# A change to a kernel

A Trainium2 kernel in raw Bass for eight cores. Each change is traced through the code before it is run; then its result is given, and at the end why.

## The inputs

From the reference program:

~~~python
D_MODEL = 1024
BATCH = 4
SEQ = 8192
DEPTH = 1
HEAD_DIM = 64
A_Q_HEADS = 8
A_KV_HEADS = 2
A_HALF_WINDOW = 128
B_HEADS = 8
B_PATTERNS = ((128, 1), (512, 4), (2048, 16))
D_FF = 2816
ROPE_THETA = 10000.0
NORM_EPS = 1e-6
FFN_RES_WEIGHT = 0.5
A_Q_W = A_Q_HEADS * HEAD_DIM
A_KV_W = A_KV_HEADS * HEAD_DIM
B_W = B_HEADS * HEAD_DIM
IN_W = A_Q_W + 2 * A_KV_W + 3 * B_W
MIX_W = A_Q_W + B_W
def setup_inputs(seed: int = 0) -> dict:
    key = jax.random.key(seed)
    ks = jax.random.split(key, 16)
    f32 = jnp.float32
    nrm = lambda k, shape, scale: jax.random.normal(k, shape, f32) * scale
    gain = lambda k: 1.0 + 0.02 * jax.random.normal(k, (DEPTH, D_MODEL), f32)
    x = jax.random.normal(ks[0], (BATCH, SEQ, D_MODEL), f32)
    offsets = jax.random.randint(ks[1], (BATCH, 1), 0, 4096, dtype=jnp.int32)
    positions = (jnp.arange(SEQ, dtype=jnp.int32)[None, :] + offsets).astype(jnp.int32)
    return {
        "x": x,
        "positions": positions,
        "norm_ffn1": gain(ks[2]),
        "w_gate1": nrm(ks[3], (DEPTH, D_MODEL, D_FF), D_MODEL ** -0.5),
        "w_up1": nrm(ks[4], (DEPTH, D_MODEL, D_FF), D_MODEL ** -0.5),
        "w_down1": nrm(ks[5], (DEPTH, D_FF, D_MODEL), D_FF ** -0.5),
        "norm_mix": gain(ks[6]),
        "w_in": nrm(ks[7], (DEPTH, D_MODEL, IN_W), D_MODEL ** -0.5),
        "a_sink": nrm(ks[8], (DEPTH, A_Q_HEADS), 0.5),
        "w_out": nrm(ks[9], (DEPTH, MIX_W, D_MODEL), MIX_W ** -0.5),
        "norm_ffn2": gain(ks[10]),
        "w_gate2": nrm(ks[11], (DEPTH, D_MODEL, D_FF), D_MODEL ** -0.5),
        "w_up2": nrm(ks[12], (DEPTH, D_MODEL, D_FF), D_MODEL ** -0.5),
        "w_down2": nrm(ks[13], (DEPTH, D_FF, D_MODEL), D_FF ** -0.5),
        "norm_final": 1.0 + 0.02 * jax.random.normal(ks[14], (D_MODEL,), f32),
    }
~~~

## The kernel

This version passes the check below. Parts that the changes do not touch are left out, as marked.

~~~python
import contextlib
import math
import numpy as np
import concourse.bass as bass
import concourse.mybir as mybir
from concourse.bass_utils import run_bass_kernel_spmd
F32 = mybir.dt.float32
BF16 = mybir.dt.bfloat16
I32 = mybir.dt.int32
ALU = mybir.AluOpType
AF = mybir.ActivationFunctionType
P = 128
DM = 1024
DFF = 2816
NFC = 22
# ... lines 16 to 19 left out
LOC = 5120
TT = 512
EPS = 1e-6
INW = 2304
# ... lines 24 to 54 left out
def piece(kind, k, q, col, n, kn, blk, outs):
    return dict(kind=kind, k=k, q=q, col=col, n=n, kn=kn, blk=blk, outs=outs)
def batches_b(hf):
# ... lines 58 to 60 left out
    def d1(jj, col, left, right, kn=P):
# ... lines 62 to 65 left out
        if left and right:
            dims = [[q_at(ma + 8) - q_at(ma), 2], [32, 16], [1, 8]]
        else:
            dims = [[32, 16], [1, 8]]
# ... lines 70 to 75 left out
        t0 = -64 + 128 * j if kn == P else 0
        return piece("d1", (t0 - kt0, 1), (q_at(ma) - q_at(qm0), dims), col, n, kn, jj, outs)
    def d4(b, jj, col, left, right, kn=P):
# ... lines 79 to 81 left out
        k0 = 4 * (-64 + 128 * j) + b if kn == P else b
        qd = [[512, 2], [1, P]] if left and right else [[1, P]]
        od = [[32, 2], [P, 4], [1, 32]] if left and right else [[P, 4], [1, 32]]
        return piece("d4", (k0 - kt0, 4), (tl * 512 + b * P, qd), col, n, kn, 17 + 5 * b + jj, [(col, [[1, n]], b, tl * 32, od)])
    def d16(a, b, which, col, kn=P):
        r = 4 * a + b
        m0 = {"L": (64, 192)[hf], "R": (-64, 64)[hf]}[which]
        t0 = 16 * m0 + r if kn == P else r
        blk = 37 + 2 * r + (1 if which == "L" else 0)
        return piece("d16", (t0 - kt0, 16), (b * P + a * 32, [[512, 4], [1, 32]]), col, P, kn, blk, [(col, [[1, P]], b, a * P, [[1, P]])])
    def batch(pieces, kn, masks):
        res.append(dict(pieces=pieces, kn=kn, n=sum(p["n"] for p in pieces), masks=masks))
    for g in range(4):
        ps = [d1(4 * g + i + 1, 256 * i, 1, 1) for i in range(4 if g < 3 else 3)]
        masks = [(0, "LR1", [[0, len(ps)], [1, 256]])]
        if g == 3:
            ps.append(d1(16, 768, 1, 0))
            if hf:
                ps.append(d1(0, 896, 0, 1))
                masks = [(0, "LR1", [[0, 4], [1, 256]])]
            else:
                masks.append((768, "LR1", [[1, P]]))
        batch(ps, P, masks)
    if hf == 0:
        batch([d1(0, 0, 0, 1, 64)] + [d4(b, 0, P + P * b, 0, 1, 64) for b in range(4)], 64,
              [(0, "H1", [[1, P]]), (P, "H4", [[0, 4], [1, P]])])
    for b in range(4):
        ps = [d4(b, jj, 256 * (jj - 1), 1, 1) for jj in (1, 2, 3)] + [d4(b, 4, 768, 1, 0)]
        if hf:
            batch(ps + [d4(b, 0, 896, 0, 1)], P, [(0, "LR4", [[0, 4], [1, 256]])])
        else:
            batch(ps, P, [(0, "LR4", [[0, 3], [1, 256]]), (768, "LR4", [[1, P]])])
    rs = [(a, b) for b in range(4) for a in range(4)]
    if hf:
        for g in range(4):
            ps = []
            for i, (a, b) in enumerate(rs[4 * g:4 * g + 4]):
                ps += [d16(a, b, "L", 256 * i), d16(a, b, "R", 256 * i + P)]
            batch(ps, P, [(0, "LR16", [[0, 4], [1, 256]])])
    else:
        for g in range(2):
            batch([d16(a, b, "L", P * i) for i, (a, b) in enumerate(rs[8 * g:8 * g + 8])], P, [(0, "LR16", [[0, 8], [1, P]])])
        for g in range(2):
            batch([d16(a, b, "R", P * i, 64) for i, (a, b) in enumerate(rs[8 * g:8 * g + 8])], 64, [(0, "H16", [[0, 8], [1, P]])])
    return res
def batches_a(T):
    def pc(j, col, lo, hi):
        ni = hi - lo + 1
# ... lines 130 to 145 stand in the diff
    MASK_AT[_name] = NMASK
    NMASK += _n
def attention_table():
    supers = [dict(kind="B", hf=0, c=h // 2, odd=h % 2, ld=h // 2) for h in range(8)]
    supers += [dict(kind="A", hf=hf, c=c, odd=o, ld=4 + c) for c in range(4) for o in range(2) for hf in range(2)]
    supers += [dict(kind="B", hf=1, c=h // 2, odd=h % 2, ld=8 + h // 2) for h in range(8)]
    batches = []
    ld_end = {}
    for si, su in enumerate(supers):
        su["i"] = si
        if su["kind"] == "B":
# ... lines 157 to 172 left out
        su["end"] = len(batches)
        ld_end[su["ld"]] = len(batches)
    return supers, batches, ld_end
def build_program():
    nc = bass.Bass("TRN2", target_bir_lowering=False)
    def din(name, shape, dt=F32):
        return nc.dram_tensor(name, shape, dt, kind="ExternalInput")
# ... lines 180 to 183 left out
    mask_d = din("masks", [P, NMASK])
# ... lines 185 to 195 left out
    out_d = nc.dram_tensor("out", [OWN, DM], F32, kind="ExternalOutput")
    x1_d = nc.dram_tensor("x1s", [LOC, DM], F32, kind="Internal")
    qk_d = nc.dram_tensor("qks", [NCH, P, LOC], BF16, kind="Internal")
    v_d = nc.dram_tensor("vs", [LOC, VROW], BF16, kind="Internal")
    cat_d = nc.dram_tensor("cats", [32, P, 8, P], BF16, kind="Internal")
    cs_d = nc.dram_tensor("ropes", [3, 32, LOC], F32, kind="Internal")
    rt_d = nc.dram_tensor("rope_tables", [2, P, LOC], F32, kind="Internal")
    rden_d = nc.dram_tensor("rdens", [32, 2048], F32, kind="Internal")
    winb_d = nc.dram_tensor("w_in_b", [DM, INW], BF16, kind="Internal")
    woutb_d = nc.dram_tensor("w_out_b", [DM, DM], BF16, kind="Internal")
    wg2b_d = nc.dram_tensor("w_gate2_b", [DM, DFF], BF16, kind="Internal")
    wu2b_d = nc.dram_tensor("w_up2_b", [DM, DFF], BF16, kind="Internal")
    wd2b_d = nc.dram_tensor("w_down2_b", [DFF, DM], BF16, kind="Internal")
    SUPERS, BATCHES, LD_END = attention_table()
    with contextlib.ExitStack() as stack:
        big32 = stack.enter_context(nc.sbuf_tensor("big", [P, ROW32], F32))
# ... lines 212 to 215 left out
        def A32(off, dims, p0=0, n=P):
            return bass.AP(big32, p0 * ROW32 + off // 4, [[ROW32, n]] + [list(d) for d in dims])
        def A16(off, dims, p0=0, n=P):
            return bass.AP(big16, p0 * ROW16 + off // 2, [[ROW16, n]] + [list(d) for d in dims])
        def AI(off, dims, p0=0, n=P):
            return bass.AP(bigi, p0 * ROW32 + off // 4, [[ROW32, n]] + [list(d) for d in dims])
        def PS32(bank, dims, off=0, p0=0, n=P):
            return bass.AP(ps32, p0 * 4096 + bank * 512 + off, [[4096, n]] + [list(d) for d in dims])
        def PS16(bank, dims, off=0, p0=0, n=P):
            return bass.AP(ps16, p0 * 8192 + bank * 1024 + off, [[8192, n]] + [list(d) for d in dims])
        def DR(t, off, dims):
            return bass.AP(t, off, [list(d) for d in dims])
        def sem(name):
            return stack.enter_context(nc.semaphore(name))
# ... lines 230 to 236 left out
        def ffn_layout(tag, arena, wdr, gain_k, src_d, dst_d, n_tiles, final, weights=None):
# ... lines 238 to 251 left out
            F.junk = arena.get(DM * 2)
            F.gain = arena.get(DM * 4)
            F.fgain = arena.get(DM * 4) if final else None
            F.end = arena.off
# ... lines 256 to 286 left out
        def pool_ffn_weights(e, F):
            for g in range(4):
                for (w_d, o_w) in ((F.wdr[0], F.wg), (F.wdr[1], F.wu)):
                    e.dma_start(out=A16(o_w + g * 704 * 2, [[DFF, NDC], [1, 704]]),
                                in_=DR(w_d, g * 704, [[DFF, P], [P * DFF, NDC], [1, 704]])).then_inc(F.s_w[g], 16)
            e.wait_ge(r_st, 48)
            for hf in range(2):
                e.dma_start(out=A16(F.wd + hf * 11 * DM * 2, [[DM, 11], [1, DM]]),
                            in_=DR(F.wdr[2], hf * 11 * P * DM, [[DM, P], [P * DM, 11], [1, DM]])).then_inc(F.s_wd, 16)
        def ffn_transposes(e, F, k):
# ... lines 297 to 299 left out
            for dc in range(NDC):
                ins = e.transpose(out=PS16(7, [[1, P]], off=dc * P), in_=A16(F.h[k % 2] + dc * P * 2, [[1, P]]),
                                  identity=ident)
            ins.then_inc(F.s_tr, 1)
        def ffn_stats(e, F, k):
# ... lines 305 to 308 left out
            e.activation(out=A16(F.h[k % 2], [[1, DM]]), in_=A32(F.xn[k % 2], [[1, DM]]), func=AF.Square, scale=1.0 / 32.0,
                         accum_out=ss).then_inc(F.s_sq, 1)
            e.wait_ge(F.s_sq, k + 1)
            e.activation(out=ss, in_=ss, func=AF.Sqrt, bias=EPS, scale=1.0).then_inc(F.s_rt, 1)
# ... lines 313 to 326 left out
        def ffn_load_gain(e, F):
            e.dma_start(out=A32(F.gain, [[1, DM]]), in_=DR(gains_d, F.gk * DM, [[0, P], [1, DM]])).then_inc(F.s_gain, 16)
            if F.final:
                e.dma_start(out=A32(F.fgain, [[1, DM]]), in_=DR(gains_d, 3 * DM, [[0, P], [1, DM]])).then_inc(F.s_gain, 16)
        def ffn_load_xn(e, F, k):
# ... lines 332 to 335 left out
            e.dma_start(out=A32(F.xn[k % 2], [[1, DM]]),
                        in_=DR(F.src, k * P * DM, [[DM, P], [1, DM]])).then_inc(F.s_xn[k % 2], 16)
        def pe_ffn(e, F, tail=None):
            for i in range(F.n):
                hT = F.hT[i % 2]
                e.wait_ge(F.s_hT, 4 * i + 4)
                for f in range(NFC):
# ... lines 343 to 348 left out
                    for dc in range(NDC):
                        ins = e.matmul(out=PS32(f % 2, [[1, TT]]), lhsT=A16(F.wg + (dc * DFF + f * P) * 2, [[1, P]]),
                                       rhs=A16(hT + dc * TT * 2, [[1, TT]]), start=(dc == 0), stop=(dc == NDC - 1))
                    ins.then_inc(F.s_g, 1)
                    if n >= 2:
                        e.wait_ge(F.s_a, n - 1)
                    for dc in range(NDC):
                        ins = e.matmul(out=PS32(2 + f % 2, [[1, TT]]), lhsT=A16(F.wu + (dc * DFF + f * P) * 2, [[1, P]]),
                                       rhs=A16(hT + dc * TT * 2, [[1, TT]]), start=(dc == 0), stop=(dc == NDC - 1))
                    ins.then_inc(F.s_u, 1)
# ... lines 359 to 364 left out
                for s in range(4):
                    for hf in range(2):
# ... lines 367 to 369 left out
                        for f in range(NFC):
                            ins = e.matmul(out=PS32(4 + m % 3, [[1, 512]]),
# ... lines 372 to 374 left out
                        ins.then_inc(F.s_d, 1)
                    if tail is not None and i == F.n - 1:
                        tail(s)
        def act_ffn(e, F):
            for i in range(F.n):
                for f in range(NFC):
# ... lines 381 to 384 left out
                    e.activation(out=A32(F.sg, [[1, TT]]), in_=PS32(f % 2, [[1, TT]]), func=AF.Silu).then_inc(F.s_sg, 1)
# ... lines 386 to 391 left out
                if F.final:
                    for s in range(4):
# ... lines 394 to 396 left out
                        e.activation(out=A16(F.junk, [[1, DM]]), in_=A32(F.xr[k % 2], [[1, DM]]), func=AF.Square,
                                     scale=1.0 / 32.0, accum_out=ss).then_inc(F.s_fsq, 1)
                        e.wait_ge(F.s_fsq, k + 1)
                        e.activation(out=ss, in_=ss, func=AF.Sqrt, bias=EPS, scale=1.0).then_inc(F.s_frt, 1)
        def dve_ffn(e, F, tail=None):
            for i in range(F.n):
                for f in range(NFC):
# ... lines 404 to 406 left out
                    e.tensor_tensor(out=A16(F.act + f * TT * 2, [[1, TT]]), in0=A32(F.sg, [[1, TT]]),
                                    in1=PS32(2 + f % 2, [[1, TT]]), op=ALU.mult).then_inc(F.s_a, 1)
# ... lines 409 to 411 left out
                for s in range(4):
# ... lines 413 to 415 left out
                    for hf in range(2):
                        m = 2 * k + hf
                        e.wait_ge(F.s_d, m + 1)
                        xh = A32(xr + hf * 2048, [[1, 512]])
# ... lines 420 to 443 left out
        def sp_ffn(e, F, tail=None, third=None):
            for i in range(F.n):
# ... lines 446 to 449 left out
                for s in range(4):
# ... lines 451 to 455 left out
                    e.dma_start(out=A32(F.xr[k % 2], [[1, DM]]),
                                in_=DR(F.src, k * P * DM, [[DM, P], [1, DM]])).then_inc(F.s_xr[k % 2], 16)
# ... lines 458 to 466 left out
        def dve_rope(e):
            cnt = [0]
            def step(ins):
                cnt[0] += 1
                ins.then_inc(r_ang, 1)
# ... lines 472 to 497 left out
        def act_rope(e):
            fl = lambda o: A32(o, [[1, RN]])
            e.wait_ge(r_ang, 9)
            e.activation(out=fl(R_SIN), in_=fl(R_U), func=AF.Sin, bias=0.0, scale=1.0).then_inc(r_sin, 1)
            e.activation(out=fl(R_NSIN), in_=fl(R_U), func=AF.Sin, bias=0.0, scale=-1.0).then_inc(r_sin, 1)
            e.wait_ge(r_ang, 16)
            e.activation(out=fl(R_COS), in_=fl(R_U), func=AF.Sin, bias=math.pi / 2, scale=1.0).then_inc(r_sin, 1)
# ... lines 505 to 507 left out
        def sp_rope_out(e):
            for i, (o, need) in enumerate(((R_COS, 3), (R_NSIN, 2), (R_SIN, 2))):
                e.wait_ge(r_sin, need)
                e.dma_start(out=DR(cs_d, i * 32 * LOC, [[RN, 4], [LOC, 32], [1, RN]]), in_=A32(o, [[1, RN]])).then_inc(r_st, 16)
        r_rep = sem("rope_spread")
        def sp_rope_spread(e):
            e.wait_ge(r_st, 48)
            for q in range(8):
                j, f = q // 2 % 2, q % 2
                for i, row in ((0, 16 * j), (1, (2 - f) * 32 + 16 * j)):
                    e.dma_start(out=DR(rt_d, (i * P + 16 * q) * LOC, [[LOC, 16], [1, LOC]]),
                                in_=DR(cs_d, row * LOC, [[LOC, 16], [1, LOC]])).then_inc(r_rep, 16)
# ... lines 520 to 527 left out
        pc = Arena(F1.end)
# ... lines 529 to 536 left out
        def pool_casts(e):
            def load(p):
                w, wb, cols, dc, c0, wd, g, s = PIECES[p]
                e.dma_start(out=A32(o_pcf, [[1, wd]]), in_=DR(w, dc * P * cols + c0, [[cols, P], [1, wd]])).then_inc(c_ld, 16)
            def during(i):
# ... lines 542 to 546 left out
                for j in range(NSLOT):
                    n = NSLOT * (i - 1) + j
                    e.wait_ge(F1.s_a, i * NFC + 2 * j + 1)
                    if n < len(PIECES):
# ... lines 551 to 559 left out
                        e.dma_start(out=DR(wb, dc * P * cols + c0, [[cols, P], [1, wd]]), in_=A16(o_pcb, [[1, wd]])).then_inc(s, 16)
                        if n + 1 < len(PIECES):
                            load(n + 1)
                    if n % 3 == 2:
                        w, wb, r, s = CASTS[n // 3]
                        e.dma_start(out=DR(wb, r * P * DM, [[DM, P], [1, DM]]),
                                    in_=DR(w, r * P * DM, [[DM, P], [1, DM]])).then_inc(s, 16)
# ... lines 567 to 625 left out
        def pe_p_transposes(e, k):
# ... lines 627 to 629 left out
            for dc in range(NDC):
                ins = e.transpose(out=PS16(7, [[1, P]], off=dc * P), in_=A16(o_hb[k % 2] + dc * P * 2, [[1, P]]),
                                  identity=ident)
            ins.then_inc(p_tr, 1)
        def pe_proj(e):
            e.wait_ge(p_win, 32)
            for T in range(NT1):
                hT = o_hT2[T % 2]
                e.wait_ge(p_hT, 4 * T + 4)
                for i, ch in enumerate(CHUNKS[T]):
# ... lines 640 to 642 left out
                    for dc in range(NDC):
                        ins = e.matmul(out=PS32(n % 4, [[1, TT]]), lhsT=A16(o_win + (dc * INW + ch * P) * 2, [[1, P]]),
                                       rhs=A16(hT + dc * TT * 2, [[1, TT]]), start=(dc == 0), stop=(dc == NDC - 1))
                    ins.then_inc(p_mm, 1)
                    if i in tr_at(T):
                        pe_p_transposes(e, 4 * (T + 1) + tr_at(T)[i])
                    if i in v_at(T):
# ... lines 650 to 653 left out
                        for dc in range(NDC):
                            ins = e.matmul(out=PS32(4 + v % 2, [[1, 512]]), lhsT=A16(hT + (dc * TT + s * P) * 2, [[1, P]]),
                                           rhs=A16(o_win + (dc * INW + NCH * P) * 2, [[1, 512]]),
                                           start=(dc == 0), stop=(dc == NDC - 1))
                        ins.then_inc(p_vm, 1)
                        if v < NVA:
                            if v:
                                e.wait_ge(p_va, v)
                            for dc in range(NDC):
                                ins = e.matmul(out=PS32(6, [[1, P]]), lhsT=A16(hT + (dc * TT + s * P) * 2, [[1, P]]),
                                               rhs=A16(o_win + (dc * INW + NCH * P + 512) * 2, [[1, P]]),
                                               start=(dc == 0), stop=(dc == NDC - 1))
                            ins.then_inc(p_vam, 1)
        def act_proj(e):
            def stats(k):
# ... lines 669 to 672 left out
                e.activation(out=A16(o_hb[k % 2], [[1, DM]]), in_=A32(o_xa[k % 4], [[1, DM]]), func=AF.Square,
                             scale=1.0 / 32.0, accum_out=ss).then_inc(p_sq, 1)
                e.wait_ge(p_sq, k + 1)
                e.activation(out=ss, in_=ss, func=AF.Sqrt, bias=EPS, scale=1.0).then_inc(p_rt, 1)
            def norm(k):
                e.wait_ge(p_rc, k + 1)
                e.activation(out=A16(o_hb[k % 2], [[1, DM]]), in_=A32(o_xa[k % 4], [[1, DM]]), func=AF.Copy,
                             scale=A32(o_small + 4 * (64 + k), [[1, 1]])).then_inc(p_h, 1)
# ... lines 681 to 693 left out
            for hf in range(2):
                e.dma_start(out=A16(o_win + hf * 4 * INW * 2, [[INW, 4], [1, INW]]),
                            in_=DR(winb_d, hf * 4 * P * INW, [[INW, P], [P * INW, 4], [1, INW]])).then_inc(p_win, 16)
            e.wait_ge(r_rep, 16 * 16)
            for i, o in enumerate((o_cosT, o_sinT)):
                e.dma_start(out=A32(o, [[1, 2 * TT]]), in_=DR(rt_d, i * P * LOC, [[LOC, P], [1, 2 * TT]])).then_inc(p_tab, 16)
# ... lines 700 to 704 left out
            for i, o in enumerate((o_cosT, o_sinT)):
                e.dma_start(out=A32(o + 2 * TT * 4, [[1, LOC - 2 * TT]]),
                            in_=DR(rt_d, i * P * LOC + 2 * TT, [[LOC, P], [1, LOC - 2 * TT]])).then_inc(p_tab2, 16)
            for T in range(NT1):
                for i in range(len(CHUNKS[T])):
                    if i in tr_at(T):
                        ready(4 * (T + 1) + tr_at(T)[i])
                    if i in v_at(T):
# ... lines 713 to 719 left out
                        e.copy(out=A16(row, [[65, 8], [1, 64]]), in_=PS32(4 + v % 2, [[64, 8], [1, 64]])).then_inc(p_v, 1)
                        if v < NVA:
                            e.wait_ge(p_vam, v + 1)
                            e.copy(out=A16(row + VW * 2, [[65, 2], [1, 64]]), in_=PS32(6, [[64, 2], [1, 64]])).then_inc(p_va, 1)
# ... lines 724 to 732 left out
        def dve_proj(e):
            dve_p_recip(e, 5)
            e.wait_ge(p_tab, 32)
            for T in range(NT1):
                if T == 2:
                    e.wait_ge(p_tab2, 32)
                for i, ch in enumerate(CHUNKS[T]):
# ... lines 740 to 747 left out
                    e.tensor_tensor(out=A32(o_tR[n % 2], [[1, TT]]), in0=PS32(n % 4, [[1, TT]]),
                                    in1=A32(o_sinT + T * TT * 4, [[1, TT]]), op=ALU.mult).then_inc(p_raw, 1)
                    e.tensor_tensor(out=A32(o_tC[n % NR], [[1, TT]]), in0=PS32(n % 4, [[1, TT]]),
# ... lines 751 to 753 left out
        def pool_proj(e):
            seq = [(T, ch) for T in range(NT1) for ch in CHUNKS[T]]
            e.wait_ge(p_mm, 1)
            for sl in range(NV):
                e.memset(A16(o_vrow[sl] + 64 * 2, [[65, 10], [1, 1]]), 1.0).then_inc(p_one, 1)
# ... lines 759 to 779 left out
        def sp_xa(e, k):
# ... lines 781 to 784 left out
            e.dma_start(out=A32(o_xa[k % 4], [[1, DM]]),
                        in_=DR(x1_d, k * P * DM, [[DM, P], [1, DM]])).then_inc(p_xa[k % 4], 16)
# ... lines 787 to 790 left out
        def sp_proj(e):
            seq = [(T, ch) for T in range(NT1) for ch in CHUNKS[T]]
            def store(n):
                T, ch = seq[n]
                e.wait_ge(p_add, n + 1)
                e.dma_start(out=DR(qk_d, ch * P * LOC + T * TT, [[LOC, P], [1, TT]]),
# ... lines 797 to 801 left out
            for T in range(NT1):
                for i in range(len(CHUNKS[T])):
# ... lines 804 to 810 left out
                    if i in v_at(T):
# ... lines 812 to 816 left out
                        e.dma_start(out=DR(v_d, v * P * VROW, [[VROW, P], [1, w]]),
                                    in_=A16(o_vrow[v % NV], [[1, w]])).then_inc(p_st[v % NV], 16)
            store(NCHK - 1)
        def proj_done(e):
            for sl in range(NV):
                e.wait_ge(p_st[sl], 16 * len(range(sl, NSUB1, NV)))
            for sl in range(NG):
                e.wait_ge(p_qs[sl], 16 * len(range(sl, NCHK, NG)))
# ... lines 825 to 844 left out
        assert aa.off >= F1.end
# ... lines 846 to 856 left out
        a_sink_s = sem("a_sink")
        a_es = sem("a_exp_sink")
        a_ld = [sem("a_qk_load%d" % i) for i in range(2)]
        a_lkA = sem("a_kA_load")
        a_lv1 = sem("a_vB_d1")
# ... lines 862 to 867 stand in the diff
        a_O = sem("a_pv")
        a_ev = [sem("a_out_copied%d" % b) for b in range(4)]
        ACT_BANKS = (1, 3)
        DVE_BANKS = (0, 2)
        a_rdl = sem("a_den_load")
# ... lines 873 to 877 left out
        NSUP = len(SUPERS)
        NBAT = len(BATCHES)
        LDS = [("B", 0, c) for c in range(4)] + [("A", 0, c) for c in range(4)] + [("B", 1, c) for c in range(4)]
# ... lines 881 to 883 left out
        def load_qk(e, ld):
            kind, hf, c = LDS[ld]
            sl = ld % 2
            ch = c if kind == "A" else 5 + c
            q0, nq = (0, OWN) if kind == "A" else (2048 * hf, 2048)
            e.dma_start(out=A16(o_QE[sl], [[1, nq]], p0=0, n=64),
                        in_=DR(qk_d, ch * P * LOC + q0, [[LOC, 64], [1, nq]])).then_inc(a_ld[sl], 16)
            e.dma_start(out=A16(o_QO[sl], [[1, nq]], p0=64, n=64),
                        in_=DR(qk_d, (ch * P + 64) * LOC + q0, [[LOC, 64], [1, nq]])).then_inc(a_ld[sl], 16)
            if kind == "B":
                k0, nk = (1024, 4096) if hf else (0, 3072)
                e.dma_start(out=A16(o_K[sl], [[1, nk]]),
                            in_=DR(qk_d, (9 + c) * P * LOC + k0, [[LOC, P], [1, nk]])).then_inc(a_ld[sl], 16)
        def vblocks(e, blk, nblk, blk_step, tok, tok_step, blk_tok, s, n=P):
            e.dma_start(out=A16(v_at_block(blk), [[blk_step * VW, nblk], [1, VW]], n=n),
                        in_=DR(v_d, tok * VROW, [[tok_step * VROW, n], [blk_tok * VROW, nblk], [1, VW]])).then_inc(s, 16)
# ... lines 900 to 927 stand in the diff
                su = bt["su"]
                sl = su["ld"] % 2
                if i == 0 or BATCHES[i - 1]["su"]["ld"] != su["ld"]:
                    e.wait_ge(a_ld[sl], LD_CNT[su["ld"]])
                    if su["kind"] == "A":
# ... lines 933 to 935 left out
                qb = o_QO[sl] if su["odd"] else o_QE[sl]
                kb = o_kA if su["kind"] == "A" else o_K[sl]
                for p in bt["pieces"]:
                    ins = e.matmul(out=PS32(2 * (i % 2), [[1, p["n"]]], off=p["col"], n=p["kn"]),
                                   lhsT=A16(kb + p["k"][0] * 2, [[p["k"][1], p["kn"]]]),
                                   rhs=A16(qb + p["q"][0] * 2, p["q"][1]), start=True, stop=True, skip_group_check=True)
                ins.then_inc(a_S, 1)
            def values(i):
                bt = BATCHES[i]
                su = bt["su"]
                isB = su["kind"] == "B"
# ... lines 947 to 955 stand in the diff
                for p, (col, cdims, bank, off, dims) in outs:
                    b = bank if isB else bt["tl"]
                    fresh = bt["first"] and b not in touched
                    if fresh:
                        touched.add(b)
                        if su["i"]:
                            e.wait_ge(a_ev[b], su["i"])
                    lhsT = (A16(v_at_block(p["blk"]) + h * 130, [[1, 65]], n=p["kn"]) if isB else
                            A16(o_vA + (p["blk"] * 130 + su["odd"] * 65) * 2, [[1, 65]], n=p["kn"]))
                    ins = e.matmul(out=PS32(4 + b, dims, off=off, n=65), lhsT=lhsT,
                                   rhs=A16(o_pT[i % NPT] + col * 2, cdims, n=p["kn"]),
                                   start=fresh, stop=False, skip_group_check=True)
                ins.then_inc(a_O, 1)
# ... lines 969 to 980 left out
        def copy_out(e, bt, b):
            su = bt["su"]
            out = A32(o_HB[su["i"] % NHB] + b * 2048, [[1, 512]], n=65)
            src = PS32(4 + b, [[1, 512]], n=65)
            if su["kind"] == "B":
                return e.copy(out=out, in_=src) if b in ACT_BANKS else e.tensor_copy(out, src)
            es = A32(o_es + 4 * (su["c"] + 4 * su["odd"]), [[1, 1]], n=65)
            if b in ACT_BANKS:
                return e.activation(out=out, in_=src, func=AF.Identity, bias=es, scale=1.0)
            return e.tensor_scalar(out=out, in0=src, scalar1=es, scalar2=None, op0=ALU.add)
        def act_attn(e):
            def evac(i):
# ... lines 993 to 995 left out
                if set(bt["ends"]) & set(ACT_BANKS):
                    e.wait_ge(a_O, i + 1)
# ... lines 998 to 1002 left out
            for i, bt in enumerate(BATCHES):
                e.wait_ge(a_S, i + 1)
                if i >= NPT:
                    e.wait_ge(a_O, i - NPT + 1)
                e.activation(out=A16(o_pT[i % NPT], [[1, bt["n"]]], n=bt["kn"]),
                             in_=PS32(2 * (i % 2), [[1, bt["n"]]], n=bt["kn"]), func=AF.Exp, scale=0.125).then_inc(a_E, 1)
# ... lines 1009 to 1019 left out
        def dve_attn(e):
            def evac(i):
# ... lines 1022 to 1024 left out
                if set(bt["ends"]) & set(DVE_BANKS):
                    e.wait_ge(a_O, i + 1)
# ... lines 1027 to 1031 left out
            def normalize(s):
                su = SUPERS[s]
# ... lines 1034 to 1036 left out
                if su["kind"] == "B":
                    dims, out = [[1, 2048]], [[1, 2048]]
                else:
                    dims, out = [[512, 4], [32, 16], [1, 32]], [[32, 4], [P, 16], [1, 32]]
                e.tensor_tensor(out=A16(o_CT[s % 2], out, n=64), in0=A32(o_HB[s % NHB], dims, n=64),
                                in1=A32(o_RB[s % 2], dims, n=64), op=ALU.mult).then_inc(a_cm, 1)
# ... lines 1043 to 1049 left out
            for su in SUPERS:
                due[su["end"] + 5] = su["i"]
                late[su["end"] + 12] = su["i"]
            for i in range(NBAT + 13):
                if i < NBAT:
                    bt = BATCHES[i]
# ... lines 1056 to 1062 stand in the diff
                if 1 <= i <= NBAT and BATCHES[i - 1]["ends"]:
                    if BATCHES[i - 1]["su"]["i"] == 8 and BATCHES[i - 1]["tl"] == 0:
                        e.wait_ge(a_es, 1)
                    evac(i - 1)
                if i in due:
                    recip(due[i])
                if i in late:
# ... lines 1070 to 1075 stand in the diff
                            in_=A16(o_CT[s % 2], [[P, 16], [1, P]], n=64)).then_inc(a_cs[s % 2], 16)
        def sp_attn_first(e):
            for sl in range(NV):
                e.wait_ge(p_st[sl], 16 * len(range(sl, 17, NV)))
            load_v(e, 0, ("d1",))
            for sl in range(NG):
                e.wait_ge(p_qs[sl], 16 * len(range(sl, CHUNK0[5] + 10, NG)))
            for sl in range(2):
                e.wait_ge(F1.s_st[sl], 16 * 2 * F1.n)
            e.wait_ge(a_zq, 2)
            load_qk(e, 0)
        def sp_attn(e):
# ... lines 1088 to 1090 left out
            load_v(e, 0, ("d4", "d16"))
            e.wait_ge(a_zq, 4)
            load_qk(e, 1)
            e.dma_start(out=A16(o_kA, [[1, 33 * P]]), in_=DR(qk_d, 4 * P * LOC, [[LOC, P], [1, 33 * P]])).then_inc(a_lkA, 16)
            e.dma_start(out=A16(o_vA, [[130, 33], [1, 130]]),
                        in_=DR(v_d, VW, [[VROW, P], [P * VROW, 33], [1, 130]])).then_inc(a_lvA, 16)
            for s, su in enumerate(SUPERS):
# ... lines 1098 to 1101 left out
                if su["end"] == LD_END[su["ld"]] and su["ld"] + 2 < len(LDS):
                    e.wait_ge(a_O, su["end"])
                    load_qk(e, su["ld"] + 2)
                e.wait_ge(a_rd, s + 1)
                e.dma_start(out=DR(rden_d, s * 2048, [[16, P], [1, 16]]), in_=A32(o_RD[s % 2], [[1, 16]])).then_inc(a_rst, 16)
                e.wait_ge(a_rst, 16 * (s + 1))
                if s >= 2:
# ... lines 1109 to 1116 stand in the diff
                                in_=DR(woutb_d, 0, [[DM, P], [P * DM, NDC], [1, DM]])).then_inc(o_wo_s, 16)
        def attn_done(e):
            for sl in range(2):
                e.wait_ge(a_cs[sl], 16 * (NSUP // 2))
        ar = Arena(F1.wg)
        g_wg = ar.get(NDC * DFF * 2)
        g_act = ar.get(NFC * TT * 2)
        g_sg = ar.get(TT * 4)
        assert ar.off <= o_wo
        ar = Arena(o_wo + NDC * DM * 2)
        g_wu = ar.get(NDC * DFF * 2)
        g_wd = ar.get(NFC * DM * 2)
        g_hT = ar.get(NDC * TT * 2)
        g_xn = [ar.get(DM * 4) for _ in range(2)]
        g_xr = [ar.get(DM * 4) for _ in range(2)]
# ... lines 1132 to 1137 stand in the diff
        o_mm = sem("o_proj")
        o_r = sem("o_resid")
        o_st = [sem("o_store%d" % i) for i in range(2)]
        g_s_w = [sem("g_gate_up_w%d" % g) for g in range(4)]
        g_s_wd = sem("g_down_w")
        g_s_gain = sem("g_final_gain")
        g_s_sq = sem("g_sumsq")
        g_s_rt = sem("g_root")
        g_s_rc = sem("g_recip")
        g_s_h = sem("g_h")
# ... lines 1148 to 1158 left out
        g_s_frc = sem("g_fin_recip")
        g_s_fo = sem("g_fin_out")
        g_s_st = [sem("g_store%d" % i) for i in range(2)]
        def rows(t_d, k):
            hf, b, a = k // 16, k // 4 % 4, k % 4
            return DR(t_d, (2048 * hf + 4 * a + b) * DM, [[16 * DM, P], [1, DM]])
        def pe_last(e):
            def oproj(k):
                e.wait_ge(o_cl, 16 * (k + 1))
                for hh in range(2):
                    m = 2 * k + hh
# ... lines 1170 to 1176 stand in the diff
                e.wait_ge(g_s_h, k + 1)
                if k:
                    e.wait_ge(g_s_hT, k)
                for dc in range(NDC):
                    ins = e.transpose(out=PS16(7, [[1, P]], off=dc * P), in_=A16(g_h + dc * P * 2, [[1, P]]), identity=ident)
                ins.then_inc(g_s_tr, 1)
# ... lines 1183 to 1188 left out
            for i in range(NT2):
                e.wait_ge(g_s_hT, 4 * i + 4)
                e.wait_ge(o_r, 8 * (i + 1))
                for f in range(NFC):
# ... lines 1193 to 1198 left out
                    for dc in range(NDC):
                        ins = e.matmul(out=PS32(f % 2, [[1, TT]]), lhsT=A16(g_wg + (dc * DFF + f * P) * 2, [[1, P]]),
                                       rhs=A16(g_hT + dc * TT * 2, [[1, TT]]), start=(dc == 0), stop=(dc == NDC - 1))
                    ins.then_inc(g_s_g, 1)
                    if n >= 2:
                        e.wait_ge(g_s_a, n - 1)
                    for dc in range(NDC):
                        ins = e.matmul(out=PS32(2 + f % 2, [[1, TT]]), lhsT=A16(g_wu + (dc * DFF + f * P) * 2, [[1, P]]),
                                       rhs=A16(g_hT + dc * TT * 2, [[1, TT]]), start=(dc == 0), stop=(dc == NDC - 1))
                    ins.then_inc(g_s_u, 1)
# ... lines 1209 to 1211 left out
                for s in range(4):
# ... lines 1213 to 1216 left out
                    for hf in range(2):
# ... lines 1218 to 1220 left out
                        for f in range(NFC):
                            ins = e.matmul(out=PS32(4 + m % 3, [[1, 512]]), lhsT=A16(g_act + (f * TT + s * P) * 2, [[1, P]]),
                                           rhs=A16(g_wd + (f * DM + hf * 512) * 2, [[1, 512]]), start=(f == 0), stop=(f == NFC - 1))
                        ins.then_inc(g_s_d, 1)
                if i + 1 < NT2:
                    transposes(4 * (i + 1) + 3)
        def act_last(e):
            junk = A16(g_sg, [[1, DM]])
# ... lines 1229 to 1235 stand in the diff
            def norm(k):
# ... lines 1237 to 1243 stand in the diff
                e.copy(out=A16(g_hT + (k % 4) * P * 2, [[TT, NDC], [1, P]]),
                       in_=PS16(7, [[P, NDC], [1, P]])).then_inc(g_s_hT, 1)
            e.wait_ge(c_gu, 16 * 64)
            gate_up_weights(e, 0)
            for s in range(4):
# ... lines 1249 to 1253 left out
            for i in range(NT2):
                for f in range(NFC):
# ... lines 1256 to 1259 left out
                    e.activation(out=A32(g_sg, [[1, TT]]), in_=PS32(f % 2, [[1, TT]]), func=AF.Silu).then_inc(g_s_sg, 1)
                e.wait_ge(g_s_a, (i + 1) * NFC)
                for s in range(4):
# ... lines 1263 to 1270 left out
                    e.activation(out=junk, in_=A32(g_xr[k % 2], [[1, DM]]), func=AF.Square, scale=1.0 / 32.0,
                                 accum_out=ss).then_inc(g_s_fsq, 1)
                    e.wait_ge(g_s_fsq, k + 1)
                    e.activation(out=ss, in_=ss, func=AF.Sqrt, bias=EPS, scale=1.0).then_inc(g_s_frt, 1)
                if i + 1 < NT2:
                    evac(4 * i + 7)
        def dve_last(e):
            def add(k):
                e.wait_ge(o_xl[k % 2], 16 * (k // 2 + 1))
# ... lines 1280 to 1293 stand in the diff
                    e.wait_ge(g_s_sg, n + 1)
                    e.wait_ge(g_s_u, n + 1)
                    e.tensor_tensor(out=A16(g_act + f * TT * 2, [[1, TT]]), in0=A32(g_sg, [[1, TT]]),
                                    in1=PS32(2 + f % 2, [[1, TT]]), op=ALU.mult).then_inc(g_s_a, 1)
                for s in range(4):
# ... lines 1299 to 1303 left out
                    for hf in range(2):
                        m = 2 * k + hf
                        e.wait_ge(g_s_d, m + 1)
                        xh = A32(xr + hf * 2048, [[1, 512]])
                        e.scalar_tensor_tensor(out=xh, in0=PS32(4 + m % 3, [[1, 512]]), scalar=0.5, in1=xh,
                                               op0=ALU.mult, op1=ALU.add).then_inc(g_s_r, 1)
                    ss = A32(o_small + 4 * (128 + k), [[1, 1]])
                    xa = A32(xr, [[1, DM]])
# ... lines 1312 to 1323 stand in the diff
                if k + 4 < NSUB2:
                    store_x(k + 4)
                e.wait_ge(g_s_fo, k + 1)
                e.dma_start(out=rows(out_d, k), in_=A32(g_xr[k % 2], [[1, DM]])).then_inc(g_s_st[k % 2], 16)
        def gate_up_weights(e, g):
            for (w_d, o_w) in ((wg2b_d, g_wg), (wu2b_d, g_wu)):
                e.dma_start(out=A16(o_w + g * 704 * 2, [[DFF, NDC], [1, 704]]),
# ... lines 1331 to 1356 stand in the diff
            e.dma_start(out=A32(g_fgain, [[1, DM]]), in_=DR(gains_d, 3 * DM, [[0, P], [1, DM]])).then_inc(g_s_gain, 16)
            e.wait_ge(c_wd2, 16 * 22)
            for hf in range(2):
                e.dma_start(out=A16(g_wd + hf * 11 * DM * 2, [[DM, 11], [1, DM]]),
                            in_=DR(wd2b_d, hf * 11 * P * DM, [[DM, P], [P * DM, 11], [1, DM]])).then_inc(g_s_wd, 16)
            for i in range(NT2):
# ... lines 1363 to 1365 left out
                if more:
                    load_cat(4 * i + 4)
                    load_x(4 * i + 4)
                    load_x(4 * i + 5)
                for s in range(4):
                    if more and s < 3:
                        load_cat(4 * i + 5 + s)
                    if more and s < 2:
                        load_x(4 * i + 6 + s)
# ... lines 1375 to 1418 left out
        def _(e):
# ... lines 1420 to 1430 left out
            for sl in range(2):
                e.wait_ge(g_s_st[sl], 16 * (NSUB2 // 2))
    return nc
def _masks():
# ... lines 1435 to 1443 left out
        return (c[None, :] <= k).astype(np.float32)
    def H(c):
        m = np.zeros((P, P), np.float32)
        m[0:64] = R(c)[64:128]
        return m
# ... lines 1449 to 1455 stand in the diff
    cols = []
    for c in range(4):
        cols += [c * 64 + d, (c + 4) * 64 + d]
    cols += [512 + d, 576 + d]
    cols += [768 + h * 64 + d for h in range(8)]
# ... lines 1461 to 1463 left out
def _w_out_order():
    rows = []
    for c in range(4):
        rows += [np.arange(c * 64, c * 64 + 64), np.arange((c + 4) * 64, (c + 4) * 64 + 64)]
    return np.concatenate(rows + [np.arange(512, 1024)])
# ... lines 1469 to 1473 left out
def make_in_maps(inputs):
# ... lines 1475 to 1481 left out
    masks = _masks()
    common = {
        "invf": invf, "ident": ident, "masks": masks, "gains": np.ascontiguousarray(gains),
# ... lines 1485 to 1496 left out
    for c in range(8):
        b, hf = c // 2, c % 2
# ... lines 1499 to 1504 left out
        m = dict(common)
# ... lines 1506 to 1515 left out
        b, hf = c // 2, c % 2
# ... lines 1517 to 1522 left out
~~~

## The check

Each version is built for the chip and then run in the instruction-level simulator with its race detector on. The run must end, and the outputs must be finite and agree with the reference within bounds. A version can fail by a data race, a semaphore race, a deadlock, NaN or inf, wrong values, a read of memory that it has not written, or a refusal by the build. The simulator fills memory that was never written with NaN and refuses most reads of bytes that still belong to an earlier tile. The race detector takes semaphore waits and drains, with what follows from them, as order. Queue order serves between TensorE's matmuls and transposes, except in the row-tile case below; on another engine it does not order a compute instruction's write after an earlier compute instruction's read, whatever the distance. It also counts as data races, when nothing orders them, two engines on one PSUM bank and 32-partition quadrant, reads included; two matmuls from different row tiles of one tiling mode into one bank and quadrant; and two Pool instructions in which different Q7 cores both read or both write the same 16 partitions, the cores being counted from each operand's start partition. A wait on an engine's compute instruction covers its earlier compute instructions. Most reads of SBUF or PSUM bytes last written under another tensor's name are refused, padding included.

## Change 1, to the kernel above

~~~diff
--- before.py
+++ after.py
@@ -130,16 +130,16 @@
         return piece("a", (P * (4 * T + j), 1), (T * 512 + 8 * lo, [[8, ni], [32, 16], [1, 8]]), col, P * ni, P, 4 * T + j,
                      [(col, [[1, P * ni]], 0, 8 * lo, [[8, ni], [32, 16], [1, 8]])])
     if T:
-        one = [pc(1, 0, 0, 2), pc(-1, 384, 0, 0), pc(2, 512, 1, 3), pc(4, 896, 3, 3)]
-        name = "A0"
+        one = [pc(-1, 0, 0, 0), pc(1, 128, 0, 2), pc(2, 512, 1, 3), pc(4, 896, 3, 3)]
+        m1 = (0, "A0", [[384, 3], [1, 256]])
     else:
         one = [pc(1, 0, 0, 2), pc(4, 384, 3, 3), pc(2, 512, 1, 3)]
-        name = "A1"
+        m1 = (0, "A1", [[1, 896]])
     two = [pc(0, 0, 0, 1), pc(3, 256, 2, 3)]
     n1 = sum(p["n"] for p in one)
-    return [dict(pieces=one, kn=P, n=n1, masks=[(0, name, [[1, n1]])]),
-            dict(pieces=two, kn=P, n=512, masks=[(0, "A2", [[1, 512]])])]
-MASKS = (("LR1", 256), ("LR4", 256), ("LR16", 256), ("H1", 128), ("H4", 128), ("H16", 128), ("A0", 1024), ("A1", 896), ("A2", 512))
+    return [dict(pieces=one, kn=P, n=n1, masks=[m1]),
+            dict(pieces=two, kn=P, n=512, masks=[(128, "A2", [[1, 256]])])]
+MASKS = (("LR1", 256), ("LR4", 256), ("LR16", 256), ("H1", 128), ("H4", 128), ("H16", 128), ("A0", 1024), ("A1", 896), ("A2", 256))
 MASK_AT = {}
 NMASK = 0
 for _name, _n in MASKS:
@@ -862,6 +862,9 @@
         a_lv4 = sem("a_vB_d4")
         a_lv16 = sem("a_vB_d16")
         a_lvA = sem("a_vA_load")
+        a_lw1 = sem("a_vB_d1_second")
+        a_lw4 = sem("a_vB_d4_second")
+        a_lw16 = sem("a_vB_d16_second")
         a_S = sem("a_scores")
         a_E = sem("a_exp")
         a_M = sem("a_masked")
@@ -900,28 +903,29 @@
         def load_v(e, hf, kinds, part=None):
             if "d1" in kinds:
                 if hf:
-                    vblocks(e, 0, 17, 1, 1984, 1, 128, a_lv1)
+                    vblocks(e, 0, 17, 1, 1984, 1, 128, a_lw1)
                 else:
                     vblocks(e, 1, 16, 1, 64, 1, 128, a_lv1)
                     vblocks(e, 0, 1, 1, 0, 1, 128, a_lv1, n=64)
             if "d4" in kinds:
                 for b in range(4) if part is None else (part,):
                     if hf:
-                        vblocks(e, 17 + 5 * b, 5, 1, 1792 + b, 4, 512, a_lv4)
+                        vblocks(e, 17 + 5 * b, 5, 1, 1792 + b, 4, 512, a_lw4)
                     else:
                         vblocks(e, 17 + 5 * b + 1, 4, 1, 256 + b, 4, 512, a_lv4)
                 if not hf:
                     vblocks(e, 17, 4, 5, 0, 4, 1, a_lv4, n=64)
             if "d16" in kinds:
                 if part in (None, 0):
-                    vblocks(e, 38, 16, 2, 3072 if hf else 1024, 16, 1, a_lv16)
+                    vblocks(e, 38, 16, 2, 3072 if hf else 1024, 16, 1, a_lw16 if hf else a_lv16)
                 if part in (None, 1):
                     if hf:
-                        vblocks(e, 37, 16, 2, 1024, 16, 1, a_lv16)
+                        vblocks(e, 37, 16, 2, 1024, 16, 1, a_lw16)
                     else:
                         vblocks(e, 37, 16, 2, 0, 16, 1, a_lv16, n=64)
         V_SECOND = {8: ("d1", None), 9: ("d4", 0), 10: ("d4", 1), 11: ("d4", 2), 12: ("d4", 3), 13: ("d16", 0), 14: ("d16", 1)}
-        V_CNT = {0: {"d1": 32, "d4": 80, "d16": 32}, 1: {"d1": 48, "d4": 144, "d16": 64}}
+        V_CNT = {0: {"d1": (a_lv1, 32), "d4": (a_lv4, 80), "d16": (a_lv16, 32)},
+                 1: {"d1": (a_lw1, 16), "d4": (a_lw4, 64), "d16": (a_lw16, 32)}}
         def pe_attn(e):
             def scores(i):
                 bt = BATCHES[i]
@@ -947,9 +951,10 @@
                 h = 2 * su["c"] + su["odd"]
                 e.wait_ge(a_M, i + 1)
                 if su["i"] in (0, 24):
-                    for kind, s in (("d1", a_lv1), ("d4", a_lv4), ("d16", a_lv16)):
+                    for kind in ("d1", "d4", "d16"):
                         if any(p["kind"] == kind for p in bt["pieces"]):
-                            e.wait_ge(s, V_CNT[su["hf"]][kind])
+                            s, n = V_CNT[su["hf"]][kind]
+                            e.wait_ge(s, n)
                 elif bt["first"] and su["i"] == 8:
                     e.wait_ge(a_lvA, 16)
                 outs = [(p, o) for p in bt["pieces"] for o in p["outs"]]
@@ -1056,7 +1061,7 @@
                     e.wait_ge(a_E, i + 1)
                     for mi, (col, name, dims) in enumerate(bt["masks"]):
                         n0 = dims[-1][1]
-                        pd = [[n0, dims[0][1]], [1, n0]] if len(dims) == 2 else dims
+                        pd = [[n0, dims[0][1]], [1, n0]] if dims[0][0] == 0 else dims
                         pa = A16(o_pT[i % NPT] + col * 2, pd, n=bt["kn"])
                         ins = e.tensor_tensor(out=pa, in0=pa, in1=A16(o_msk + MASK_AT[name] * 2, dims, n=bt["kn"]), op=ALU.mult)
                     ins.then_inc(a_M, 1)
@@ -1070,6 +1075,10 @@
                     normalize(late[i])
         def pool_attn(e):
             for s, su in enumerate(SUPERS):
+                if s == 8:
+                    e.wait_ge(a_O, SUPERS[7]["end"])
+                if s in V_SECOND:
+                    load_v(e, 1, V_SECOND[s][0], V_SECOND[s][1])
                 ch = su["c"] + (0 if su["kind"] == "A" else 4)
                 e.wait_ge(a_cm, s + 1)
                 e.dma_start(out=DR(cat_d, (su["hf"] * 16 * P + 64 * su["odd"]) * 1024 + ch * P, [[1024, 64], [P * 1024, 16], [1, P]]),
@@ -1109,8 +1118,6 @@
                     e.wait_ge(a_cm, s - 1)
                 e.dma_start(out=A32(o_RB[s % 2], [[1, 2048]], n=64),
                             in_=DR(rden_d, s * 2048, [[0, 64], [1, 2048]])).then_inc(a_rb, 16)
-                if s in V_SECOND:
-                    load_v(e, 1, V_SECOND[s][0], V_SECOND[s][1])
                 if s == 25:
                     e.wait_ge(c_wout, 16 * 8)
                     e.dma_start(out=A16(o_wo, [[DM, NDC], [1, DM]]),
@@ -1132,6 +1139,10 @@
         g_h = ar.get(DM * 2)
         g_cat = ar.get(DM * 2)
         g_fgain = ar.get(DM * 4)
+        def g_cat_at(k):
+            return g_act + k * DM * 2 if k < 4 else g_cat
+        def g_x_at(k):
+            return g_act + 4 * DM * 2 + (k - 2) * DM * 4 if k in (2, 3) else g_xn[k % 2]
         o_wo_s = sem("o_wout")
         o_cl = sem("o_cat_load")
         o_xl = [sem("o_x_load%d" % i) for i in range(2)]
@@ -1170,7 +1181,7 @@
                     if m >= 4:
                         e.wait_ge(o_r, m - 3)
                     for cc in range(NDC):
-                        ins = e.matmul(out=PS32(m % 4, [[1, 512]]), lhsT=A16(g_cat + cc * P * 2, [[1, P]]),
+                        ins = e.matmul(out=PS32(m % 4, [[1, 512]]), lhsT=A16(g_cat_at(k) + cc * P * 2, [[1, P]]),
                                        rhs=A16(o_wo + (cc * DM + hh * 512) * 2, [[1, 512]]), start=(cc == 0), stop=(cc == NDC - 1))
                     ins.then_inc(o_mm, 1)
             def transposes(k):
@@ -1229,7 +1240,7 @@
             def stats(k):
                 ss = A32(o_small + 4 * k, [[1, 1]])
                 e.wait_ge(o_r, 2 * k + 2)
-                e.activation(out=junk, in_=A32(g_xn[k % 2], [[1, DM]]), func=AF.Square, scale=1.0 / 32.0,
+                e.activation(out=junk, in_=A32(g_x_at(k), [[1, DM]]), func=AF.Square, scale=1.0 / 32.0,
                              accum_out=ss).then_inc(g_s_sq, 1)
                 e.wait_ge(g_s_sq, k + 1)
                 e.activation(out=ss, in_=ss, func=AF.Sqrt, bias=EPS, scale=1.0).then_inc(g_s_rt, 1)
@@ -1237,7 +1248,7 @@
                 e.wait_ge(g_s_rc, k + 1)
                 if k:
                     e.wait_ge(g_s_tr, k)
-                e.activation(out=A16(g_h, [[1, DM]]), in_=A32(g_xn[k % 2], [[1, DM]]), func=AF.Copy,
+                e.activation(out=A16(g_h, [[1, DM]]), in_=A32(g_x_at(k), [[1, DM]]), func=AF.Copy,
                              scale=A32(o_small + 4 * k, [[1, 1]])).then_inc(g_s_h, 1)
             def evac(k):
                 e.wait_ge(g_s_tr, k + 1)
@@ -1280,14 +1291,15 @@
                 for hh in range(2):
                     m = 2 * k + hh
                     e.wait_ge(o_mm, m + 1)
-                    xh = A32(g_xn[k % 2] + hh * 2048, [[1, 512]])
+                    xh = A32(g_x_at(k) + hh * 2048, [[1, 512]])
                     e.tensor_tensor(out=xh, in0=PS32(m % 4, [[1, 512]]), in1=xh, op=ALU.add).then_inc(o_r, 1)
                 ss = A32(o_small + 4 * k, [[1, 1]])
                 e.wait_ge(g_s_rt, k + 1)
                 e.reciprocal(out=ss, in_=ss).then_inc(g_s_rc, 1)
             for s in range(4):
                 add(s)
-            e.wait_ge(g_s_gain, 16)
+            for sl in range(2):
+                e.wait_ge(o_st[sl], 32)
             for i in range(NT2):
                 for f in range(NFC):
                     n = i * NFC + f
@@ -1312,12 +1324,14 @@
                     e.wait_ge(g_s_frt, k + 1)
                     e.reciprocal(out=ss, in_=ss).then_inc(g_s_frc, 1)
                     e.wait_ge(g_s_frc, k + 1)
+                    if k == 0:
+                        e.wait_ge(g_s_gain, 16)
                     e.scalar_tensor_tensor(out=xa, in0=xa, scalar=ss, in1=A32(g_fgain, [[1, DM]]), op0=ALU.mult,
                                            op1=ALU.mult).then_inc(g_s_fo, 1)
         def pool_last(e):
             def store_x(k):
                 e.wait_ge(o_r, 2 * k + 2)
-                e.dma_start(out=rows(x1_d, k), in_=A32(g_xn[k % 2], [[1, DM]])).then_inc(o_st[k % 2], 16)
+                e.dma_start(out=rows(x1_d, k), in_=A32(g_x_at(k), [[1, DM]])).then_inc(o_st[k % 2], 16)
             for s in range(4):
                 store_x(s)
             for k in range(NSUB2):
@@ -1331,26 +1345,22 @@
                             in_=DR(w_d, g * 704, [[DFF, P], [P * DFF, NDC], [1, 704]])).then_inc(g_s_w[g], 16)
         def sp_last(e):
             def load_cat(k):
-                if k:
+                if k > 4:
                     e.wait_ge(o_mm, 2 * k)
-                e.dma_start(out=A16(g_cat, [[1, DM]]), in_=DR(cat_d, k * P * 1024, [[1024, P], [1, 1024]])).then_inc(o_cl, 16)
+                e.dma_start(out=A16(g_cat_at(k), [[1, DM]]), in_=DR(cat_d, k * P * 1024, [[1024, P], [1, 1024]])).then_inc(o_cl, 16)
             def load_x(k):
-                if k >= 2:
+                if k >= 4:
                     e.wait_ge(o_st[k % 2], 16 * (k // 2))
                     e.wait_ge(g_s_h, k - 1)
-                e.dma_start(out=A32(g_xn[k % 2], [[1, DM]]), in_=rows(x1_d, k)).then_inc(o_xl[k % 2], 16)
+                e.dma_start(out=A32(g_x_at(k), [[1, DM]]), in_=rows(x1_d, k)).then_inc(o_xl[k % 2], 16)
             def load_xr(k):
                 e.wait_ge(o_st[k % 2], 16 * (k // 2 + 1))
                 if k >= 2:
                     e.wait_ge(g_s_st[k % 2], 16 * (k // 2))
                 e.dma_start(out=A32(g_xr[k % 2], [[1, DM]]), in_=rows(x1_d, k)).then_inc(g_s_xr[k % 2], 16)
-            load_cat(0)
-            load_x(0)
-            load_x(1)
-            for k in range(1, 4):
+            for k in range(4):
                 load_cat(k)
-                if k < 3:
-                    load_x(k + 1)
+                load_x(k)
             e.wait_ge(c_gu, 16 * 64)
             for g in range(1, 4):
                 gate_up_weights(e, g)
@@ -1449,7 +1459,7 @@
     M = np.ones((P, P), np.float32)
     l, r = L(c1), R(c1)
     parts = {"LR1": [l, r], "LR4": [L(c4), R(c4)], "LR16": [L(nat), R(nat)], "H1": [H(c1)], "H4": [H(c4)], "H16": [H(nat)],
-             "A0": [l, M, r, r, l, M, r, l], "A1": [l, M, r, l, l, M, r], "A2": [M, r, l, M]}
+             "A0": [r, l, M, r, l, M, r, l], "A1": [l, M, r, l, l, M, r], "A2": [r, l]}
     return np.ascontiguousarray(np.concatenate([np.concatenate(parts[n], 1) for n, _ in MASKS], 1))
 def _w_in_order():
     d = np.concatenate([np.arange(0, 16), np.arange(32, 48), np.arange(16, 32), np.arange(48, 64)])
~~~

### Trace

1. Hunks in diff order.
 - `batches_a`: for T>0 the first batch starts with `pc(-1, 0, 0, 0)`, with new mask entries; A2 shrinks to 256.
 - Semaphores `a_lw1`, `a_lw4`, `a_lw16` are added.
 - `load_v` for hf=1 counts on them, and `V_CNT` holds (semaphore, count) pairs.
 - `values` unpacks the pairs.
 - The DVE mask pattern `pd` tests `dims[0][0] == 0`.
 - `pool_attn` issues the second V loads, and `sp_attn` loses them.
 - `g_cat_at` and `g_x_at` place cat tiles 0-3 and x tiles 2-3 in `g_act`.
 - `oproj`, `stats`, `norm`, `add`, `store_x`, `load_cat`, `load_x` use them.
 - DVE waits `o_st` for 32 before the FFN, and the `g_s_gain` wait moves to k == 0.
 - The SP prologue becomes four `load_cat(k)`, `load_x(k)` pairs, and the guards become `k > 4` and `k >= 4`.
 - `_masks` reorders A0 and cuts A2.

2. Masks for A, T>0. Pieces fill 0-127 (j=-1), 128-511 (j=1), 512-895 (j=2), 896-1023 (j=4). No piece crosses column 512, so no matmul leaves its bank. The table `[r, l, M, r, l, M, r, l]` gives r to j=-1, l M r to j=1, l M r to j=2 and l to j=4, the old assignment per piece. `[[384, 3], [1, 256]]` touches 0-255, 384-639, 768-1023; the gaps 256-383 and 640-767 are exactly the two M blocks. For the second batch, columns 128-383 meet `[r, l]`, the middle of the old `[M, r, l, M]`. The values agree.

3. `pd`: B entries such as `[[0, 4], [1, 256]]` have first step 0 and become `[[256, 4], [1, 256]]`. `[[1, P]]` and `[[1, 896]]` have first step 1 and stay. `[[384, 3], [1, 256]]` stays, on both the tile and the mask. A2 is the last mask, so no offset moves.

4. Are unmasked columns read too early? PE waits `a_M` for i+1, and DVE waited `e.wait_ge(a_E, i + 1)` before the mask. The exp that wrote the gaps is therefore ordered before the PE read. For reuse of the slot, ACT waits `a_O` for i-NPT+1. This closes.

5. The A bank now starts with a smaller piece under `start=fresh`. The Trainium skill's PSUM page says the first flag clears the whole bank's bits on the written quadrants, and later unflagged matmuls overwrite where bits are clear. All pieces have 65 output partitions, so the same quadrants are covered. The sum is independent of the first piece's width.

6. Second V loads. Counts: d1 is one DMA, 16; d4 is four, 64; d16 is two, 32. `V_CNT[1]` holds 16, 64, 32. For hf=0, d1 is 2 DMAs (32), d4 is 4+1 (80), d16 is 2 (32). PE waits for each total only, so mixed completions cannot satisfy a wait early.
 - Overwrite: Pool waits `a_O` for `SUPERS[7]["end"]`, when PE has read every hf=0 block; A supers read `o_vA`.
 - Source: `v_d` is stored by SP. Pool has passed `a_cm` for 8, which follows DVE's use of SP's `a_rb` load for super 7, so whatever SP waited before that is inherited. The SP waits at lines 1088-1090 are left out.
 - Progress: super 7's normalization precedes Pool's s=8, and the last load, at s=14, needs only `a_cm` for 14. Super 24 comes later. No cycle.
 - Both sides are bf16, so no cast is needed, and a Pool DMA is legal.

7. `g_act` overlay. `g_act` has 22*512*2 = 22528 bytes. Cat tiles take 0-8191, x2 takes 8192-12287, x3 takes 12288-16383. Nothing reaches `g_sg`. The call sites that put `attn_done` before `sp_last` are left out.

8. Does DVE overwrite `g_act` early? PE's cat reads: `add(3)` waited `o_mm` for 8. Pool stores of x2 and x3: `o_st[0]` and `o_st[1]` for 32, that is stores 0, 2 and 1, 3; store 4 needs `add(4)`, later on DVE, so it cannot supply these counts. ACT's `norm(3)`: it precedes ACT's first Silu, and PE's up matmul (`g_s_u`) follows `g_s_hT` for 4. This closes.

9. Later tiles. `load_x(4)` reuses `g_xn[0]`: it waits `o_st[0]` for 32 and `g_s_h` for 3, which covers x0's store and norm(0). `load_cat(4)` writes `g_cat`, unused by k<4, so needs no wait for the buffer; `load_cat(5)` waits `o_mm` for 10, covering oproj(4). The gain wait precedes the first read of `g_fgain`, whose only load adds 16. These close.

10. Can a wait on `o_cl` be met by the wrong load? The new prologue runs `load_cat(0)`, `load_x(0)`, `load_cat(1)`, `load_x(1)`, `load_cat(2)`, `load_x(2)`, `load_cat(3)`, `load_x(3)`. Each `load_cat` ends in `.then_inc(o_cl, 16)`, the same semaphore. The guard is now `if k > 4`, so none waits. PE's `oproj(0)` does `e.wait_ge(o_cl, 16 * (k + 1))`, that is 16, while up to four loads are raising `o_cl`.
 The Trainium skill's DMA page states that each participating engine posts its own +1 when its share lands, that completion is not FIFO per issuing engine, and that two in-flight DMAs on one semaphore let an intermediate wait pass before the earlier one has landed. So 16 may be, say, 10 from cat 0 and 6 from cat 1. The same applies to oproj(1) at 32 and oproj(2) at 48.
 Before the change, `load_cat(k)` for k≥1 waited `o_mm` for 2k, so load k was not issued until oproj(k-1) had consumed its wait. That wait was removed with nothing in its place for k = 1, 2, 3, 4.

11. Same question for `o_xl`. `load_x(0)` and `load_x(2)` both raise `o_xl[0]`. The guard `k >= 4` drops the wait on `o_st[0]` for 16 that used to hold load 2 until store 0 finished. DVE's `add(0)` waits `o_xl[0]` for 16 with both in flight, and `add(1)` waits `o_xl[1]` for 16 beside load 3. The destinations differ (`g_xn` against `g_act`), but the counter is shared, so `add(0)` can start on a half-landed x0.

12. Is this tolerated by form elsewhere? The printed waits on other multi-DMA semaphores are totals (`p_win` 32, `p_tab` 32, `r_st` 48, `a_lw4` 64), have per-slot semaphores with a reuse wait (`p_xa[k % 4]`), or follow each store before the next is issued (`a_rst`). Tables are even split into `p_tab` and `p_tab2`. None closes steps 10 and 11.

13. `o_st`: stores 0 and 2 can now also overlap. DVE's and `load_x(4)`'s waits at 32 are totals. `load_xr(0)` waits 16 on `o_st[0]`; its place on SP relative to `load_x(4)` lies in left-out lines, so it is set aside.

14. Ranking. Masks, V loads, the `g_act` overlay and its release all close. The certain fault is in the prologue of the last phase: `o_cl` and `o_xl` take increments from several unordered loads in flight while waits sit at intermediate values, whatever the schedule happens to deliver. The unfinished reads of cat 0 and x0 follow from that ambiguity, so it should show first as a wait that different increments can meet: a semaphore race. What remains for a pass is a detector that takes one queue's DMA completions as ordered, which the DMA page contradicts.

Verdict before the run: it fails with a semaphore race (chance of passing: 8 in 100).

### Result

The version failed with a data race.

~~~text
RaceCondition: Single-core race (core 0)
WRITE(big) without proper synchronization with prior op WRITE(big) that updates a_vB_d1_second to 32, but this WRITE only waited on a_vB_d1_second >= 16. Both are SDMA packets (numbered per (queue, engine) ring, over the whole run, in the order their producers registered them): prior is packets on SWDGE queue 0 (qPoolDynamic) engines 0,1,2,3,4,5,6,7,8,9,10,11,12,13,14,15 (#277 on engine 0); current is packets on SWDGE queue 0 (qPoolDynamic) engines 0,1,2,3,4,5,6,7,8,9,10,11,12,13,14,15 (#280 on engine 0): same ring (engine 0), but no packet from #277 up to (not including) #280 carries DMB or W [cut]
Prior Instruction I-27368 :  PL DMACopy out=[dt.bfloat16@big_set+45696:[[105984, 128], [520, 17], [1, 520]]] in=[dt.bfloat16@vs_set+1289600:[[650, 128], [83200, 17], [1, 520]]] queue=qPoolDynamic mode=Copy oob_is_err=True cce_op=AluOpType.bypass single_packet=False ant_dge_precooked=False  update:S[a_vB_d1_second]+=16
Current Instruction I-27372 :  PL DMACopy out=[dt.bfloat16@big_set+45696:[[105984, 128], [520, 17], [1, 520]]] in=[dt.bfloat16@vs_set+1289600:[[650, 128], [83200, 17], [1, 520]]] queue=qPoolDynamic mode=Copy oob_is_err=True cce_op=AluOpType.bypass single_packet=False ant_dge_precooked=False  update:S[a_vB_d1_second]+=16
~~~

## Why change 1 failed

Another version passed the same check. Against the failing version (the hunks that bear on the fault; 2 others are left out):

~~~diff
--- before.py
+++ after.py
@@ -1078,7 +1084,7 @@
                 if s == 8:
                     e.wait_ge(a_O, SUPERS[7]["end"])
                 if s in V_SECOND:
-                    load_v(e, 1, V_SECOND[s][0], V_SECOND[s][1])
+                    load_v(e, 1, (V_SECOND[s][0],), V_SECOND[s][1])
                 ch = su["c"] + (0 if su["kind"] == "A" else 4)
                 e.wait_ge(a_cm, s + 1)
                 e.dma_start(out=DR(cat_d, (su["hf"] * 16 * P + 64 * su["odd"]) * 1024 + ch * P, [[1024, 64], [P * 1024, 16], [1, P]]),
@@ -1144,6 +1150,8 @@
         def g_x_at(k):
             return g_act + 4 * DM * 2 + (k - 2) * DM * 4 if k in (2, 3) else g_xn[k % 2]
         o_wo_s = sem("o_wout")
+        o_cl0 = [sem("o_cat_first%d" % i) for i in range(4)]
+        o_xl0 = [sem("o_x_first%d" % i) for i in range(4)]
         o_cl = sem("o_cat_load")
         o_xl = [sem("o_x_load%d" % i) for i in range(2)]
         o_mm = sem("o_proj")
@@ -1175,7 +1183,10 @@
             return DR(t_d, (2048 * hf + 4 * a + b) * DM, [[16 * DM, P], [1, DM]])
         def pe_last(e):
             def oproj(k):
-                e.wait_ge(o_cl, 16 * (k + 1))
+                if k < 4:
+                    e.wait_ge(o_cl0[k], 16)
+                else:
+                    e.wait_ge(o_cl, 16 * (k - 3))
                 for hh in range(2):
                     m = 2 * k + hh
                     if m >= 4:
@@ -1287,7 +1298,10 @@
                     evac(4 * i + 7)
         def dve_last(e):
             def add(k):
-                e.wait_ge(o_xl[k % 2], 16 * (k // 2 + 1))
+                if k < 4:
+                    e.wait_ge(o_xl0[k], 16)
+                else:
+                    e.wait_ge(o_xl[k % 2], 16 * (k // 2 - 1))
                 for hh in range(2):
                     m = 2 * k + hh
                     e.wait_ge(o_mm, m + 1)
@@ -1347,14 +1361,14 @@
             def load_cat(k):
                 if k > 4:
                     e.wait_ge(o_mm, 2 * k)
-                e.dma_start(out=A16(g_cat_at(k), [[1, DM]]), in_=DR(cat_d, k * P * 1024, [[1024, P], [1, 1024]])).then_inc(o_cl, 16)
+                e.dma_start(out=A16(g_cat_at(k), [[1, DM]]), in_=DR(cat_d, k * P * 1024, [[1024, P], [1, 1024]])).then_inc(o_cl0[k] if k < 4 else o_cl, 16)
             def load_x(k):
                 if k >= 4:
                     e.wait_ge(o_st[k % 2], 16 * (k // 2))
                     e.wait_ge(g_s_h, k - 1)
-                e.dma_start(out=A32(g_x_at(k), [[1, DM]]), in_=rows(x1_d, k)).then_inc(o_xl[k % 2], 16)
+                e.dma_start(out=A32(g_x_at(k), [[1, DM]]), in_=rows(x1_d, k)).then_inc(o_xl0[k] if k < 4 else o_xl[k % 2], 16)
             def load_xr(k):
-                e.wait_ge(o_st[k % 2], 16 * (k // 2 + 1))
+                e.wait_ge(o_st[k % 2], max(32, 16 * (k // 2 + 1)))
                 if k >= 2:
                     e.wait_ge(g_s_st[k % 2], 16 * (k // 2))
                 e.dma_start(out=A32(g_xr[k % 2], [[1, DM]]), in_=rows(x1_d, k)).then_inc(g_s_xr[k % 2], 16)
~~~

`load_v` tests `if "d1" in kinds:`, and `pool_attn` passes the bare string `V_SECOND[s][0]`. At s=13 and s=14 that string is "d16", which contains "d1", so the whole hf=1 d1 load is issued again. `a_lw1` is due to reach 16 with the load at s=8, 32 with the one at s=13 and 48 with the one at s=14. The message matches: the prior write "updates a_vB_d1_second to 32", and both instructions have the same destination and source. Before the s=14 load, Pool's latest printed wait is `a_cm` for 14; it likely reaches back only to Pool's store for s=11 (the DVE wait is left out), which covers the first load (16) but not the second.

The passing kernel had the same reload on SP. There the s=14 load followed a `rden_d` store issued after the s=13 load and `e.wait_ge(a_rst, 16 * (s + 1))`. By the Trainium skill's DMA page, an increment lands after that engine's earlier writes.

The rule, in both the message and that page, is that one ring does not order two writes. `(V_SECOND[s][0],)` makes the test a membership test and cures the fault. The two writes carry identical bytes, so by the code this race alone would leave the right values in those blocks on a chip (not run).

The trace in hindsight. Step 6 went wrong: "d1 is one DMA, 16". It took the branch per kind from `V_SECOND` without evaluating `"d1" in kinds` on a string at s=13. The printed call `load_v(e, 1, V_SECOND[s][0], V_SECOND[s][1])`, set beside `load_v(e, 0, ("d1",))`, shows the type mismatch; three d1 loads then total 48 against a wait of 16. Step 6 also asked about overwriting hf=0 blocks only, never about Pool's loads against each other. Step 12's claim that the printed waits are totals is therefore false for d1. Step 14 repeats the error when it says that the V loads close, and so its verdict names a semaphore race in the last phase, where the run reported a data race between two Pool loads.

Steps 10 and 11 found a second fault the DMA page supports: several loads in flight on `o_cl` and on `o_xl`, with intermediate waits. The message does not show it (not run separately). The passing version does not have it: `o_cl0[k]` and `o_xl0[k]` give each first load its own semaphore. Step 13 set aside `load_xr(0)`'s wait of 16; the passing version raises it to 32.

To carry over. When loads move to another queue, evaluate each call's arguments for every trip, including `in` on a string, and list every DMA that rewrites the same bytes. Then find which wait on the new queue replaces the completion wait that the old queue supplied.
